# A change to a kernel

A Trainium2 kernel in raw Bass. Each change is traced through the code before it is run; then its result is given, and at the end why.

## The inputs

From the reference program:

~~~python
D_MODEL = 1024
BATCH = 1
SEQ = 512
DEPTH = 2
N_MIX_HEADS = 16
HEAD_DIM = D_MODEL // N_MIX_HEADS
N_HEADS_DIL = 6
DILATED_PAIRS = ((128, 1), (512, 4), (2048, 16))
N_HEADS_DIFF = 4
DIFF_QK_DIM = HEAD_DIM // 2
N_HEADS_SB = 6
D_MIX = (N_HEADS_DIL + N_HEADS_DIFF + N_HEADS_SB) * HEAD_DIM
IN_SIZES = (N_HEADS_DIL * HEAD_DIM,) * 3 + (N_HEADS_DIFF * 2 * DIFF_QK_DIM,) * 2 + (N_HEADS_DIFF * HEAD_DIM,) + (N_HEADS_SB * HEAD_DIM,) * 3
D_IN = sum(IN_SIZES)
D_FF = 2816
Q_BLOCK = 128
NORM_EPS = 1e-6
N_NORMS = 6
D_MIX_2 = D_MODEL
HG_WIDTH = D_MIX_2 // 2
HG_HEAD_DIM = 128
HG_HEADS = HG_WIDTH // HG_HEAD_DIM
HG_CHUNK = 64
NSA_WIDTH = D_MIX_2 - HG_WIDTH
NSA_HEAD_DIM = 64
NSA_HEADS = NSA_WIDTH // NSA_HEAD_DIM
NSA_KV_GROUPS = 2
NSA_HPG = NSA_HEADS // NSA_KV_GROUPS
CMP_BLOCK = 32
CMP_STRIDE = 16
CMP_HIDDEN = 128
SLC_BLOCK = 64
SLC_TOPK = 16
SLC_LOCAL = 2
WINDOW = 512
Q_BLOCK_2 = 64
N_BUCKETS = 32
MAX_DISTANCE = 128
ALPHA = (2.0 * DEPTH) ** 0.25
def setup_inputs(seed=0):
    out = dict(first_inputs(seed))
    for name, value in second_inputs(seed + 1).items():
        if name != "x":
            out[name + "_2"] = value
    return out
def setup_inputs(seed=0):
    import zlib
    import numpy as np
    out = dict(_drawn_inputs(seed))
    spreads = {}
    factors = {'diff_subln_gain': 3.321,
     'hg_lb_param_2': 4.544,
     'hg_norm_w_2': 8.0,
     'cmp_pos_k_2': 64.0,
     'cmp_pos_v_2': 47.011,
     'rel_bias_2': 8.0}
    for name, (base, spread) in spreads.items():
        noise = np.random.default_rng([zlib.crc32(name.encode()), seed]).standard_normal(out[name].shape)
        drawn = base * np.exp(spread * noise) if base else spread * noise
        out[name] = __import__('jax').numpy.asarray(drawn.astype(out[name].dtype))
    for name, factor in factors.items():
        out[name] = (out[name] * factor).astype(out[name].dtype)
    return out
~~~

## The kernel

This version passes the check below. Parts that the changes do not touch are left out, as marked.

~~~python
from contextlib import ExitStack
import math
import numpy as np
import concourse.bass as bass
from concourse import mybir
F32 = mybir.dt.float32
F32R = mybir.dt.float32r
BF16 = mybir.dt.bfloat16
ALU = mybir.AluOpType
ACT = mybir.ActivationFunctionType
AX_X = mybir.AxisListType.X
P = 128
S = 512
NT = S // P
# ... lines 15 to 20 left out
WIDE = KD * P
# ... lines 22 to 29 left out
DH = 64
# ... lines 31 to 34 left out
NSA = 8
# ... lines 36 to 42 left out
        self.tensor, self.width, self.at = tensor, width, 0
# ... lines 44 to 50 left out
def build(nc, t):
    ctx = ExitStack()
    with ctx:
        bank = [ctx.enter_context(nc.psum_tensor(f"bank{i}", [P, 512], F32)) for i in range(8)]
        base = -(-nc.sbuf_base // 64) * 64
        def at(name, floats, shape, dt=F32):
# ... lines 57 to 83 left out
        negR = at("negR", M + MW - 2 * P, [P, 2, P], F32R)
        acc = at("acc", M + MW, [P, S])[:, :]
        mix = at("mix", M, [P, MW])
        projT = mix[:, 0:16 * S].rearrange("p (c s) -> p c s", c=16)
        nsem = {}
        def sem(name):
            nsem[name] = ctx.enter_context(nc.semaphore(name))
            return nsem[name]
        slot_in = [sem(f"slot_in{i}") for i in range(NSLOT)]
        w_hi = sem("w_hi")
        w_lo = sem("w_lo")
        slots_done = sem("slots_done")
        xsq_ready = sem("xsq_ready")
        xsq_summed = sem("xsq_summed")
        acc_steps = sem("acc_steps")
        stat_ready = sem("stat_ready")
        g_scaled = sem("g_scaled")
        h_hi = sem("h_hi")
        gsteps = sem("gsteps")
        o_hi = sem("o_hi")
        tab_in = sem("tab_in")
        g_free = sem("g_free")
        span_in = sem("span_in")
        silu_ready = sem("silu_ready")
        sq_ready = sem("sq_ready")
        sq_used = sem("sq_used")
        ln_ready = sem("ln_ready")
        rs_ready = sem("rs_ready")
        t_ready = sem("t_ready")
        x_ready = sem("x_ready")
        h_ready = sem("h_ready")
        par_in = sem("par_in")
        par_ready = sem("par_ready")
        seq = sem("seq")
        io = sem("io")
        x_in = [sem(f"x_in{i}") for i in range(4)]
        bias_out = ctx.enter_context(nc.semaphore("bias_out"))
        r_steps = sem("r_steps")
        tp_free = sem("tp_free")
        vp_free = sem("vp_free")
        s_ready = sem("s_ready")
        p_max = sem("p_max")
        p_exp = sem("p_exp")
        p_rec = sem("p_rec")
        p_norm = sem("p_norm")
        p_second = sem("p_second")
        p_turn = sem("p_turn")
        p_back = sem("p_back")
        o_ready = sem("o_ready")
        o_taken = sem("o_taken")
        z_ready = sem("z_ready")
        z_abs = sem("z_abs")
        z_exp = sem("z_exp")
        z_ln = sem("z_ln")
        z_sp = sem("z_sp")
        z_cum = sem("z_cum")
        z_parts = sem("z_parts")
        z_w = sem("z_w")
        z_pv = sem("z_pv")
        d_sq = sem("d_sq")
        d_sum = sem("d_sum")
        d_rs = sem("d_rs")
        d_out = sem("d_out")
        y_done = sem("y_done")
        tile_done = sem("tile_done")
        early_out = sem("early_out")
        tab_first = sem("tab_first")
        tab_rest = sem("tab_rest")
        c_ready = sem("c_ready")
        x_scaled = sem("x_scaled")
        mean_out = sem("mean_out")
        mean_kept = sem("mean_kept")
        early_mid = sem("early_mid")
        shift_ready = sem("shift_ready")
        c_sq = sem("c_sq")
        c_sum = sem("c_sum")
        e_ready = sem("e_ready")
        e_sq = sem("e_sq")
        v_ready = sem("v_ready")
        var_ready = sem("var_ready")
        sub_ready = sem("sub_ready")
        w_in1 = sem("w_in1")
        win = sem("win")
        c_hid = sem("c_hid")
        c_act = sem("c_act")
        c_out = sem("c_out")
# ... lines 170 to 176 stand in the diff
        f_dve = sem("f_dve")
        k_turn = sem("k_turn")
        k_back = sem("k_back")
        suf_ready = sem("suf_ready")
        suf_exp = sem("suf_exp")
        kd_ready = sem("kd_ready")
        lf_parts = sem("lf_parts")
        dec_ready = sem("dec_ready")
        dec_exp = sem("dec_exp")
        q_dec = sem("q_dec")
        k_dec = sem("k_dec")
        a_ready = sem("a_ready")
        a_mask = sem("a_mask")
        u_ready = sem("u_ready")
        st_ready = sem("st_ready")
        ho_ready = sem("ho_ready")
        hsq = sem("hsq")
        hsum = sem("hsum")
        hrs = sem("hrs")
        hout = sem("hout")
        hmix = sem("hmix")
        silu_g = sem("silu_g")
        gate_ready = sem("gate_ready")
        sc = Layout(work, 3072)
        sq = sc.take(2 * S).rearrange("p (b s) -> p b s", b=2)
        lnv = sc.take(S)
        rs = sc.take(S)
        tmp = sc.take(2 * S).rearrange("p (b s) -> p b s", b=2)
        gnext = small[:, 344:352]
        rlog = small[:, 340:344]
        rcol = small[:, 336:340]
        NEG1, MEAN, HEAD_MEAN, NEG_FROM, IDENT, AFTER, MASK = range(7)
        onesD, blk64, negL, ident, negones = (mats[:, i, :] for i in (MEAN, HEAD_MEAN, NEG_FROM, IDENT, NEG1))
        def slot_sem(eng, n, i=0, per=0):
            eng.wait_ge(slot_in[n % NSLOT], i * (16 * per // NSLOT) + 16 * (n // NSLOT + 1))
        def landed(eng, n, i=0, per=0):
            eng.wait_ge(w_lo, i * per + (n + 1))
        spares = set()
        ahead = set()
        by_vector = set()
        def buffer_before(n):
            n -= NSLOT
            while n in spares or n in ahead:
                n -= NSLOT
            return n
        def parts_of(n, per=0):
            if per == 0 and n in spares:
                return spareH[:, :], spareL[:, :]
            if per == 0 and n in ahead:
                return aheadH[:, :], aheadL[:, :]
            return wH[:, n % NSLOT, :], wL[:, n % NSLOT, :]
        def product(eng, out, n, c0, c1, hi, lo, first, last, per=0):
            a, b = (v[:, c0:c1] for v in parts_of(n, per))
            eng.matmul(out, a, hi, start=first, stop=False)
            eng.matmul(out, a, lo, start=False, stop=False)
            return eng.matmul(out, b, hi, start=False, stop=last)
        def load(eng, n, src, width, i=0, per=0):
            if per or n >= NSLOT:
                eng.wait_ge(w_lo, i * per + (n - NSLOT + 1))
            eng.dma_start(ring[:, n % NSLOT, 0:width], src).then_inc(slot_in[n % NSLOT], 16)
        def stream(eng, layer, arr, first, count, n0, width):
            def src(k):
                return arr[bass.ds(layer, 1), bass.ds(k, 1), :, 0:width].rearrange("a b p n -> (a b p) n")
            loops = count // NSLOT
            if loops:
                with eng.Fori(0, loops) as i:
                    for k in range(NSLOT):
                        load(eng, n0 + k, src(i * NSLOT + (first + k)), width, i, NSLOT)
            for k in range(loops * NSLOT, count):
                load(eng, n0 + k, src(first + k), width)
        def stream_down(eng, layer, arr, first, n0):
            with eng.Fori(0, KD // 2) as i:
                for k in range(6):
                    w = DOWN[k % 3] * P
                    load(eng, n0 + k, arr[bass.ds(layer, 1), bass.ds(i * 6 + (first + k), 1), :, 0:w]
                         .rearrange("a b p n -> (a b p) n"), w, i, 6)
        def hi(eng, n, width=WIDE, i=0, per=0):
            if n >= total_slots[0]:
                return
            slot_sem(eng, n, i, per)
# ... lines 257 to 261 left out
        def lo(eng, n, width=WIDE, i=0, per=0):
# ... lines 263 to 274 left out
        def los(eng, a, b):
            for n in range(a, b):
                lo(eng, n, width(n))
        def add_squares(eng, r, m, i=0, per=0):
# ... lines 279 to 291 left out
        def pe_stat_out(eng, r):
            eng.wait_ge(sq_used, 8 * r + 7 + 2)
            eng.matmul(bank[6][:, :], onesD, acc, start=True, stop=False, skip_group_check=True)
            eng.wait_ge(sq_ready, 8 * r + 8)
            eng.matmul(bank[6][:, :], onesD, sq[:, 1, :], start=False, stop=True,
                       skip_group_check=True).then_inc(stat_ready, 1)
        def pe_stat_in(eng, p, columns=False):
            eng.wait_ge(xsq_summed, p + 1)
            if columns:
                for tile in range(NT):
                    eng.matmul(bank[3][:, tile:tile + 1], acc[:, tile * P:(tile + 1) * P],
                               onesD[:, 0:1], start=True, stop=True, skip_group_check=True)
            eng.matmul(bank[6][:, :], onesD, acc, start=True, stop=True).then_inc(stat_ready, 1)
        def act_root(eng, q, eps, on=6):
# ... lines 306 to 312 left out
        def act_split(eng, xr, gains, squares, third=None):
# ... lines 314 to 347 left out
        def dve_post(eng, q, n, g, third, h0=None, gains=None, b=None):
# ... lines 349 to 358 left out
        def pair_of(eng, n, h0, banks=(0, 2)):
            landed(eng, n + 1)
            for kc in range(KD):
# ... lines 362 to 364 left out
                for out, a, b in two:
                    eng.matmul(out, a, hH[:, kc, :], start=(kc == 0), stop=False, skip_group_check=True)
                    eng.matmul(out, b, hH[:, kc, :], start=False, stop=False, skip_group_check=True)
                eng.wait_ge(h_ready, h0 + kc + 1)
                for out, a, b in two:
                    mm = eng.matmul(out, a, hL[:, kc, :], start=False, stop=(kc == KD - 1), skip_group_check=True)
                    if kc == KD - 1:
                        mm.then_inc(slots_done, 1)
        def pe_ffn(eng, c, n0, h0, free, stat=None, norm=None):
# ... lines 374 to 430 left out
        def act_y(eng, r, n1, per_tile, m, i=0, per=0):
# ... lines 432 to 434 left out
        def dve_y(eng, r, m, i=0, per=0):
# ... lines 436 to 444 left out
        def act_silu(eng, c, n0, stat=None, third=False):
# ... lines 446 to 470 left out
        def pool_silu(eng, n0):
            for k in range(0 if n0 else 1, 4):
                lo(eng, n0 + 2 + k)
            with eng.Fori(1, KF // 2) as i:
                for k in range(4):
                    lo(eng, n0 + 2 + k, WIDE, i, 4)
# ... lines 477 to 479 left out
        def act_down(eng, n1, take, within=None):
# ... lines 481 to 493 left out
        def pool_down(eng, n1):
            with eng.Fori(0, KD // 2 - 1) as i:
                for s in range(6):
                    lo(eng, n1 + s + 2, WIDE, i, 6)
            for s in range(6):
                lo(eng, n1 + 3 * (KD - 2) + s + 2, WIDE)
        def act_ffn(eng, c, r, n0, q, third=False):
# ... lines 501 to 534 left out
        def pe_proj_T(eng, n0, a, z, banks, h0=None, stat=None):
# ... lines 536 to 550 left out
        T_SCALES = ([-DH ** -0.5] * 3 + [1.0] * 3 + [-32 ** -0.5] * 2 + [1.0] * 2
                    + [DH ** -0.5] * 3 + [1.0] * 3)
# ... lines 553 to 579 left out
        def pe_proj_N(eng, n0, banks, w=512, per=(2, 2, 2, 2), taken=None):
# ... lines 581 to 596 left out
        def dve_proj_N(eng, n0, banks, dst, w=512, slots=4, scale=None):
# ... lines 598 to 631 left out
        def operands(pair, g, w):
            if pair < DIL // 2:
                return QA + pair, KA + pair, g * DH, (g + 1) * DH
            lo = g * DH + w * 32
            return QB + pair - DIL // 2, KB + pair - DIL // 2, lo, lo + 32
        LAG = 3
        def pe_soft(eng):
            eng.wait_ge(tp_free, T_FIRST)
            def scores(u):
# ... lines 641 to 643 left out
                for k in range(first_map[u], len(maps)):
# ... lines 645 to 647 left out
                    q, kk, lo, hi = operands(pair, g, w)
                    if k >= 4:
                        eng.wait_ge(p_max, k - 3)
                    eng.matmul(bank[k % 4][:, 0:(i + 1) * P], projT[lo:hi, q, i * P:(i + 1) * P],
                               projT[lo:hi, kk, 0:(i + 1) * P], start=True, stop=True).then_inc(s_ready, 1)
# ... lines 653 to 664 left out
            def pv(pair):
# ... lines 666 to 668 left out
                for j in range(NT):
                    for g in range(2):
                        h = 2 * pair + g
                        mm = eng.matmul(bank[HEADS_OUT][g * DH:(g + 1) * DH, j * P:S],
                                        V1[:, j, h * DH:(h + 1) * DH], probT[:, g, j, j * P:S],
                                        start=(j == 0), stop=(j == NT - 1), skip_group_check=True)
# ... lines 675 to 805 left out
        def z_pair(eng, pair, parts=(0, 1, 3, 2)):
# ... lines 807 to 809 left out
            for a in parts:
                c0, c1 = zcols(a, a * P, S)
                for h in heads:
                    lo = (h % 2) * DH
                    eng.matmul(zb(h, a)[:, c0:c1], projT[lo:lo + DH, KC + pair, a * P:(a + 1) * P],
                               projT[lo:lo + DH, QC + pair, a * P:S], start=(a != 3), stop=False,
                               skip_group_check=True)
                for h in heads:
                    mm = eng.matmul(zb(h, a)[:, c0:c0 + P], matsb[:, 0, :], matsb[:, 1, :],
                                    start=False, stop=True, skip_group_check=True)
                    if a == 2:
                        mm.then_inc(z_ready, 1)
        def pe_stick(eng):
            def cum(h):
                for n, b in enumerate(Z_ORDER):
                    eng.wait_ge(z_parts, 8 * h + 2 * n + 2)
                    for a in range(b + 1):
                        c0, c1 = zcols(a, b * P, S)
                        for part in (spH, spL):
                            mm = eng.matmul(zb(h, a)[:, c0:c1], negR[:, 0 if a == b else 1, :],
                                            part[:, h % 2, triangle(b):triangle(b) + (NT - b) * P],
                                            start=False, stop=True, skip_group_check=True)
                mm.then_inc(z_cum, 1)
            def pv(pair):
                eng.wait_ge(z_w, 8 * (pair + 1))
                eng.wait_ge(o_taken, 5 + pair)
                for a in range(NT):
                    for h in (2 * pair, 2 * pair + 1):
                        lo = (h % 2) * DH
                        mm = eng.matmul(bank[7][lo:lo + DH, a * P:S],
                                        V1[:, a, 640 + h * DH:640 + (h + 1) * DH],
                                        wts[:, h % 2, triangle(a):triangle(a) + (NT - a) * P],
                                        start=(a == 0), stop=(a == NT - 1), skip_group_check=True)
# ... lines 843 to 927 left out
        def pe_tile(eng, out, n0, per, m, made, parts_h, parts_l, qs=None):
# ... lines 929 to 943 left out
        def pe_early1(eng, m, qs=None):
# ... lines 945 to 1019 left out
        with nc.Block() as block:
            @block.sync
            def _(sp):
# ... lines 1023 to 1031 left out
                sp.dma_start(t["row"], rows8).then_inc(w_in1, 16)
# ... lines 1033 to 1036 left out
                sp.dma_start(spread, t["row"].unsqueeze(0).broadcast_to([P, NSA, 640])).then_inc(w_in1, 16)
# ... lines 1038 to 1082 left out
        for layer in range(DEPTH):
            with nc.Block() as block:
# ... lines 1085 to 1178 left out
                def _(pool):
# ... lines 1180 to 1184 left out
                    lo(pool, n_next + 2)
            with nc.Block() as block:
                start_layer(block)
        HQ, HGT, NQ, KCM, VCM, KSL, KWI = 0, 4, 8, 12, 13, 14, 15
# ... lines 1189 to 1207 left out
        vcmp = sc.take(128)
        valid = sc.take(1)
        sc.at = -(-sc.at // 8) * 8
# ... lines 1211 to 1215 left out
        sc.at = both_at
# ... lines 1217 to 1291 left out
        def dve_windows(eng, kind):
            if kind == 0:
                eng.wait_ge(tp_free, 2)
            for dst, j, pos_ in ((winK, KCM, posk), (winV, VCM, posv))[kind:kind + 1]:
                for g in range(2):
                    lo = g * DH
                    src = projT[lo:lo + DH, j, :].rearrange("p (n i) -> p i n", i=16)
                    for odd in range(2):
                        out = dst[odd * DH:(odd + 1) * DH, :, g * NCMP:(g + 1) * NCMP]
                        for half in range(2):
                            at_pos = pos_[lo:lo + DH, 16 * half + odd:16 * half + odd + 15:2]
                            eng.tensor_tensor(out[:, 8 * half:8 * half + 8, :],
                                              src[:, odd:odd + 15:2, half:half + NCMP],
                                              at_pos.unsqueeze(2).broadcast_to([DH, 8, NCMP]),
                                              ALU.add).then_inc(win, 1)
        def pe_compress(eng):
# ... lines 1308 to 1310 left out
            for kind, (w1, src) in enumerate(((w1k, winK), (w1v, winV))):
                for i in range(16):
                    mm = eng.matmul(bank[0][:, kind * 64:kind * 64 + 2 * NCMP], w1[:, i, :], src[:, i, :],
                                    start=(i == 0), stop=(i == 15), skip_group_check=True)
            mm.then_inc(c_hid, 1)
        def pe_compress_out(eng):
            eng.wait_ge(c_act, 1)
            for g in range(2):
                eng.matmul(bank[6][g * DH:(g + 1) * DH, 0:NCMP], w2k, chid[:, 0, g * NCMP:(g + 1) * NCMP],
                           start=True, stop=True, skip_group_check=True)
            for r in range(4):
                g = r % 2
                mm = eng.matmul(bank[7][32 * r:32 * r + NCMP, 0:DH], chid[:, 1, g * NCMP:(g + 1) * NCMP], w2v,
                                start=True, stop=True, skip_group_check=True)
# ... lines 1325 to 1330 left out
        def dve_compress(eng):
            eng.wait_ge(c_out, 1)
            eng.tensor_copy(kcmp[:, 0:NCMP], bank[6][:, 0:NCMP]).then_inc(c_done, 1)
            for r in range(4):
                rows_g = slice(32 * r, 32 * r + NCMP)
                eng.tensor_copy(vcmp[rows_g, 0:DH], bank[7][rows_g, 0:DH]).then_inc(c_done, 1)
# ... lines 1337 to 1344 left out
        def act_turn(eng, j):
            eng.wait_ge(slots_done, n_in2 + T2_SLOT[j] + 1)
            p = T2_ORDER[j]
            eng.activation(projT[:, p, :], bank[turn_bank(j)][:, :], ACT.Copy,
                           scale=-DH ** -0.5 if NQ <= p < NQ + 4 else 1.0).then_inc(tp_free, 1)
        def pe_turn(eng, j, kcs=range(KD)):
# ... lines 1351 to 1403 left out
        def pe_hgrn(eng):
# ... lines 1405 to 1418 left out
            def scores(u):
# ... lines 1420 to 1424 left out
                for l in range(LEVELS):
                    eng.matmul(bank[2 + l // 4][:, (l % 4) * P:(l % 4 + 1) * P], KL[:, u % 2, l, :],
                               QR[:, u % 2, l, :], start=True, stop=True, skip_group_check=True)
                eng.matmul(bank[3][:, 3 * P:4 * P], kT[:, h, b * P:(b + 1) * P],
                           projT[:, HQ + h, b * P:(b + 1) * P], start=True, stop=True,
                           skip_group_check=True).then_inc(a_ready, 1)
# ... lines 1431 to 1445 left out
            def output(u):
# ... lines 1447 to 1451 left out
                mm = eng.matmul(o, HV[:, b, h * P:(h + 1) * P], scs[:, u % 2, :], start=True,
                                stop=(b == 0), skip_group_check=True)
                if b:
                    n = 3 * h + b - 1
                    eng.wait_ge(st_ready, n + 1)
                    mm = eng.matmul(o, ST[:, n % 4, :], QI[:, u % 4, :], start=False, stop=True,
                                    skip_group_check=True)
# ... lines 1459 to 1574 left out
        def pool_hgrn(eng):
# ... lines 1576 to 1578 left out
                    eng.wait_ge(hout, h + 1)
                    eng.wait_ge(silu_g, 4)
                    eng.tensor_tensor(full, tmp[:, h % 2, :], full, ALU.mult).then_inc(hmix, 1)
                elif part == 1:
                    eng.wait_ge(hmix, 3 * h + 1)
                    eng.tensor_copy(guH[:, HQ + h, :], full).then_inc(hmix, 1)
                else:
                    eng.wait_ge(hmix, 3 * h + 2)
                    eng.tensor_tensor(guH[:, HGT + h, :], full, guH[:, HQ + h, :], ALU.subtract).then_inc(hmix, 1)
            eng.wait_ge(k_back, 4)
            for u in range(HU + 1):
                if late2_done(u) is not None:
                    n = n_in2 + T2_SLOT[T2_EARLY + late2_done(u)] + 2
                    lo(eng, n, width(n))
                if u >= 9 and (u - 9) % NT < 3:
                    gated((u - 9) // NT, (u - 9) % NT)
            for u in range(HU + 1, HU + 8):
                if (u - 9) % NT < 3:
                    gated((u - 9) // NT, (u - 9) % NT)
        sc.at = both_at
        pslot = [sc.take(4 * S).rearrange("p (w g s) -> p w g s", w=2, g=2) for _ in range(2)]
        pslot.append(mix[:, span_at:span_at + 4 * S].rearrange("p (w g s) -> p w g s", w=2, g=2))
        probS = sc.take(4096)
        probC = projT[:, KCM:KCM + 2, :]
        pslot_c = sc.take(4 * P).rearrange("p (r m n) -> p r m n", r=2, m=2)
        st3 = sc.take(64)
        least, sums, recip = ([st3[:, 6 * (3 * k + r):6 * (3 * k + r) + 6] for r in range(3)] for k in range(3))
        pT = [probS.rearrange("p (w j s) -> p w j s", w=2, j=NT), yflat.rearrange("p (w j s) -> p w j s", w=2, j=NT)]
        NU = 4 * NT
        CMP, SLC, WIN = range(3)
        MADE = ((CMP, 0), (SLC, 1), (CMP, 1), (SLC, 0), (WIN, 1), (WIN, 0))
        READ = ((SLC, 1), (CMP, 0), (CMP, 1), (SLC, 0), (WIN, 1), (WIN, 0))
        WRITTEN = (2, 3, 3, 4, 5, 6)
        FREED = (3, 1, 3, 4, 5, 6)
        def cw(i):
            return 8 * i + 7
        def cmp_slot(u, g):
            hp, i = divmod(u, NT)
            at = 64 * (i % 2) + 32 * g
            return pslot_c[:, hp % 2, i // 2, at:at + cw(i)]
        def score_bank(w, g, m):
            if w == CMP:
                return bank[4][:, 64 * g:64 * g + m]
            return bank[2 * (w - 1) + g][:, 0:m]
        def pe_nsa(eng):
            eng.wait_ge(tp_free, 13)
            eng.wait_ge(dec_exp, 2 * HU)
            eng.wait_ge(a_mask, A_MASKS * HU)
            eng.wait_ge(hout, HG - 1)
            def scores(u):
                hp, i = divmod(u, NT)
                n = (i + 1) * P
                if i == 0:
                    eng.wait_ge(tp_free, 13 + hp)
                for o, (w, g) in enumerate(MADE):
                    lo = g * DH
                    keys = (kcmp[lo:lo + DH, 0:cw(i)], projT[lo:lo + DH, KSL, 0:n], projT[lo:lo + DH, KWI, 0:n])[w]
                    if u:
                        eng.wait_ge(p_max, 6 * (u - 1) + FREED[o])
                    if w == CMP and g == 1:
                        eng.wait_ge(s_ready, 6 * u + 1)
                    eng.matmul(score_bank(w, g, cw(i) if w == CMP else n), projT[lo:lo + DH, NQ + hp, i * P:(i + 1) * P],
                               keys, start=True, stop=True).then_inc(s_ready, 1)
            def turn(u, w):
                i = u % NT
                for g in range(2):
                    eng.wait_ge(p_norm, 4 * u + 2 * (w - 1) + g + 1)
                    if u or w == WIN:
                        eng.wait_ge(p_back, 4 * u + 2 * (w - 2) + g + 1)
                    for j in range(i + 1):
                        mm = eng.transpose(bank[5 + g][:, j * P:(j + 1) * P], pslot[u % 3][:, w - 1, g, j * P:(j + 1) * P],
                                           ident)
                    mm.then_inc(p_turn, 1)
            def turn_cmp(hp):
                eng.wait_ge(c_norm, 4 * hp + 4)
                for m in range(2):
                    mm = eng.transpose(bank[4][:, (2 + m) * P:(3 + m) * P], pslot_c[:, hp % 2, m, :], ident)
                mm.then_inc(c_turn, 1)
            def pv(hp):
                eng.wait_ge(p_back, 16 * (hp + 1))
# ... lines 1659 to 1680 stand in the diff
            scores(1)
            pe_early2(eng, 0, (0, 1, 2))
            eng.wait_ge(hout, HG)
            for u in range(NU):
                if u + 2 < NU:
                    scores(u + 2)
                if u % NT == NT - 1:
                    turn_cmp(u // NT)
                turn(u, SLC)
                if u and u % NT == 0:
                    pv(u // NT - 1)
                if u == 0:
                    pe_early2(eng, 0, (3,))
                if u == 1:
                    eng.wait_ge(early_out, 1)
                    eng.matmul(bank[7][:, :], onesD, early2(0), start=True, stop=True).then_inc(mean_out, 1)
                if u in EARLY2_AT:
                    pe_early2(eng, EARLY2_AT.index(u) + 1)
                turn(u, WIN)
            pv(NSA // 2 - 1)
        EARLY2_AT = (2, 6, 7, 10, 11, 14, 15)
        guess = sq[:, 1, :]
        EARLY_BEFORE = [1 + sum(u < 4 * (hp + 1) for u in EARLY2_AT) for hp in range(NSA // 2)]
        A2 = B2 = 4
        A2_MADE = [(hmix, 3 * h + 3) for h in range(HG)]
        B2_MADE = [(o_taken, 1 + hp) for hp in range(NSA // 2)]
        def early2(m):
            return early[:, m, :] if m < 4 else early_more[:, m - 4, :]
        def pe_early2(eng, m, qs=None):
            if m == 1:
                eng.wait_ge(mean_kept, 1)
            elif m:
                eng.wait_ge(early_out, m)
            elif qs[0] == 0:
                eng.wait_ge(hrs, 2 * HG - 1)
            for k, hp in enumerate(range(3)):
                if m == 1 + sum(u < 4 * (hp + 1) for u in EARLY2_AT):
                    eng.wait_ge(o_taken, hp + 1)
            pe_tile(eng, bank[7][:, :], n_out2, A2, m, A2_MADE, [guH[:, HQ + h, :] for h in range(HG)],
                    [guH[:, HGT + h, :] for h in range(HG)], qs)
        def dve_early2(eng, m):
            eng.wait_ge(*tile_end(n_out2, A2, m, 0))
            eng.scalar_tensor_tensor(early2(m), xT[:, m, :], ALPHA, bank[7][:, :],
                                     ALU.mult, ALU.add).then_inc(early_out, 1)
        def dve_early2_mid(eng, m):
            if m == 1:
                eng.wait_ge(mean_kept, 1)
                eng.tensor_tensor(early2(0), early2(0), guess, ALU.subtract).then_inc(early_mid, 1)
            eng.wait_ge(early_out, m + 1)
            eng.tensor_tensor(early2(m), early2(m), guess, ALU.subtract).then_inc(early_mid, 1)
            if m < KD - 1:
                eng.wait_ge(early_mid, m + 1)
                if m > 1:
                    eng.wait_ge(acc_steps, m - 1)
                eng.tensor_tensor(acc, early2(0) if m == 1 else acc, early2(m), ALU.add).then_inc(acc_steps, 1)
        def act_guess(eng):
            eng.wait_ge(mean_out, 1)
            eng.activation(guess, bank[7][:, :], ACT.Copy, scale=float(KD)).then_inc(mean_kept, 1)
        def pe_out2(eng):
            n1 = n_out2 + A2
            h, l = ([v[:, kc, :] for kc in range(HG, KD)] for v in (hH, hL))
            first = (0, 1, 2)
            for m, qs in ((0, first), (1, first), (0, (3,)), (1, (3,))) + tuple((m, None) for m in range(2, KD)):
                if qs is None:
                    eng.wait_ge(acc_steps, KD - 2 + m - 1)
                if m == KD - 1:
                    pe_tile(eng, bank[4 + m % 2][:, :], n1, B2, m, B2_MADE, h, l, (0, 1, 2))
                    pe_within(0)[1](eng)
                    qs = (3,)
                pe_tile(eng, bank[4 + m % 2][:, :], n1, B2, m, B2_MADE, h, l, qs)
        def dve_out2(eng, m):
            if m == 0:
                eng.wait_ge(early_mid, KD)
            eng.wait_ge(*tile_end(n_out2 + A2, B2, m, KD // 2))
            eng.tensor_tensor(yT[:, m, :], bank[4 + m % 2][:, :], early2(m), ALU.add).then_inc(y_done, 1)
            if m < KD - 1:
                eng.wait_ge(acc_steps, KD - 2 + m)
                eng.tensor_tensor(acc, bank[4 + m % 2][:, :], acc, ALU.add).then_inc(acc_steps, 1)
        def dve_gates(eng):
            eng.wait_ge(gate_ready, 1)
# ... lines 1761 to 1767 left out
        def dve_nsa(eng):
# ... lines 1769 to 1772 left out
            def post(u):
# ... lines 1774 to 1783 left out
                both = pslot_c[:, hp % 2, i // 2, at:at + 64].rearrange("p (g n) -> p g n", g=2)[:, :, 0:cw(i)]
                eng.tensor_tensor(both, both, recip[r].rearrange("p (g w) -> p g w", g=2)[:, :, 0:1]
                                  .broadcast_to([P, 2, cw(i)]), ALU.mult).then_inc(c_norm, 1)
# ... lines 1787 to 1791 left out
            def back_cmp(hp):
# ... lines 1793 to 1795 left out
                eng.tensor_copy(probC[:, hp % 2, 0:2 * P], bank[4][:, 2 * P:4 * P]).then_inc(c_back, 1)
# ... lines 1797 to 1799 left out
            for u in range(NU + 2):
                if u < NU:
# ... lines 1802 to 1808 left out
                    for o, (w, g) in enumerate(READ):
                        table = tab2[:, hp + 4 * g, :] if hp else early[:, 6 + g, :]
                        m = cw(i) if w == CMP else n
# ... lines 1812 to 1836 left out
        def act_nsa(eng):
            def back(u):
                hp, i = divmod(u, NT)
                for w in range(2):
                    for g in range(2):
# ... lines 1842 to 1844 left out
                        eng.activation(pT[g][:, w, 0:i + 1, i * P:(i + 1) * P],
# ... lines 1846 to 1850 left out
            for u in range(NU + 2):
                if u < NU:
                    i, r = u % NT, u % 3
                    for o, (w, g) in enumerate(READ):
                        m = cw(i) if w == CMP else (i + 1) * P
# ... lines 1856 to 1868 left out
        def dve_sum(eng, q, n1, per_tile, m, i=0, per=0):
# ... lines 1870 to 1879 left out
        def add_output(eng, m, i=0, per=0):
# ... lines 1881 to 1887 left out
        def pe_within(q):
            def shift(eng):
                eng.wait_ge(acc_steps, OUT_SUMS + SHIFT)
                eng.matmul(bank[6][:, :], onesD, acc, start=True, stop=True,
                           skip_group_check=True).then_inc(shift_ready, 1)
            def sums(eng):
# ... lines 1894 to 1897 left out
                eng.matmul(bank[6][:, :], onesD, acc if q == 0 else yT[:, KD - 2, :], start=True, stop=False,
                           skip_group_check=True)
                eng.wait_ge(c_sum, 7 * q + 7)
                eng.matmul(bank[7][:, :], onesD, sqsum, start=True, stop=False, skip_group_check=True)
            return shift, sums
        def pe_layer_norm(eng, q):
            eng.wait_ge(y_done, 8 * q + 8 + 2)
            eng.matmul(bank[6][:, :], onesD, yT[:, KD - 1, :], start=False, stop=True,
                       skip_group_check=True).then_inc(e_ready, 1)
            eng.wait_ge(c_sq, 8 * q + 8)
            eng.matmul(bank[7][:, :], onesD, sq[:, 0, :], start=False, stop=True,
                       skip_group_check=True).then_inc(v_ready, 1)
# ... lines 1910 to 2001 left out
        for layer in range(DEPTH):
            with nc.Block() as block:
# ... lines 2004 to 2134 left out
                def _(pool):
# ... lines 2136 to 2141 left out
                    lo(pool, n_next2 + 2)
# ... lines 2143 to 2151 left out
def constants():
# ... lines 2153 to 2164 left out
    mats[2] = (j // DH == k // DH) / DH
# ... lines 2166 to 2247 left out
def laid_out_2(a, w_in_2, hg_lb_param_2, hg_norm_w_2, cmp_pos_k_2, cmp_w1_k_2, cmp_w2_k_2, cmp_pos_v_2,
# ... lines 2249 to 2256 left out
    order = [h * DH + g * 4 * DH + d for h in range(4) for g in range(2) for d in range(DH)]
    for l in range(DEPTH):
# ... lines 2259 to 2266 left out
        for kind, w in (("k", cmp_w1_k_2), ("v", cmp_w1_v_2)):
            w1[kind].append(w[l].reshape(16, 2, DH, P).transpose(1, 2, 0, 3).reshape(P, -1))
# ... lines 2269 to 2278 left out
def kernel(**inputs):
# ... lines 2280 to 2286 left out
    t["row"] = nc.dram_tensor("row", (NSA, 640), F32).ap()
# ... lines 2288 to 2292 left out
~~~

## The check

Each version is built for the chip and then run in the instruction-level simulator with its race detector on. The run must end, and the outputs must be finite and agree with the reference within bounds. A version can fail by a data race, a semaphore race, a deadlock, NaN or inf, wrong values, a read of memory that it has not written, or a refusal by the build. The simulator fills memory that was never written with NaN and refuses most reads of bytes that still belong to an earlier tile.

## Change 1, to the kernel above

~~~diff
--- before.py
+++ after.py
@@ -170,7 +170,6 @@
         c_done = sem("c_done")
         c_norm = sem("c_norm")
         c_zero = sem("c_zero")
-        c_half = sem("c_half")
         c_turn = sem("c_turn")
         c_back = sem("c_back")
         f_act = sem("f_act")
@@ -1659,22 +1658,23 @@
                 eng.wait_ge(c_back, hp + 1)
                 eng.wait_ge(early_out, EARLY_BEFORE[hp])
                 o = bank[7]
+                blocks = o[:, :].rearrange("p (m r s) -> p m r s", m=2, r=2)
+                def compressed(r):
+                    for g in range(2):
+                        lo, row = g * DH, 64 * r + 32 * g
+                        mm = eng.matmul(blocks[lo:lo + DH, :, r, :], vcmp[row:row + cw(r + 2), 0:DH],
+                                        probC[row:row + cw(r + 2), hp % 2, 0:2 * P], start=(r == 0), stop=(r == 1),
+                                        skip_group_check=True)
+                    return mm
+                compressed(0)
                 for w in range(2):
                     for j in range(NT):
                         for g in range(2):
                             lo = g * DH
                             eng.matmul(o[lo:lo + DH, j * P:S], vg[:, j, w * P + lo:w * P + lo + DH],
-                                       pT[g][:, w, j, j * P:S], start=(w == 0 and j == 0), stop=False,
+                                       pT[g][:, w, j, j * P:S], start=False, stop=False,
                                        skip_group_check=True)
-                for i in (0, 2, 1, 3):
-                    if i == 1:
-                        mm.then_inc(c_half, 1)
-                        eng.wait_ge(c_half, hp + 1)
-                    for g in range(2):
-                        lo, row = g * DH, 64 * (i % 2) + 32 * g
-                        mm = eng.matmul(o[lo:lo + DH, i * P:(i + 1) * P], vcmp[row:row + cw(i), 0:DH],
-                                        probC[row:row + cw(i), hp % 2, i // 2 * P:(i // 2 + 1) * P], start=False,
-                                        stop=(i == NT - 1), skip_group_check=True)
+                mm = compressed(1)
                 mm.then_inc(o_ready, 1)
             scores(0)
             pe_hgrn_last(eng)
~~~

### Trace

1. Hunks.
Hunk 1 drops the semaphore `c_half`.
Hunk 2, in `pv(hp)`, adds the view `blocks` of `bank[7]` and the helper `compressed(r)`, which reads `vcmp` and `probC`. It calls `compressed(0)` before the `w, j, g` loop and sets that loop's `start` to False. It removes the `i in (0, 2, 1, 3)` loop with its `c_half` increment and wait, and calls `compressed(1)` last, followed by `o_ready`.

2. Index map of the view. `"p (m r s) -> p m r s"` with m=2, r=2 gives s=128 over 512 columns. Block (m, r) begins at column 256m+128r, which is block i=2m+r. For r=0 the output is columns 0:128 and 256:384 (i=0, 2). For r=1 it is 128:256 and 384:512 (i=1, 3). The moving operand `probC[..., hp % 2, 0:2 * P]` holds m=0 in columns 0:128 and m=1 in 128:256. The old code took `i // 2 * P`, which is the same m. The old row was `64 * (i % 2) + 32 * g` and the new one is `64 * r + 32 * g`. These agree for all four i.

3. Operand shapes. Output is [64, 2, 128], 256 elements per partition, inside one 2 KiB bank. Moving is [K, 256] and stationary is [K, 64]. K is `cw(2)` = 23 for r=0 and `cw(3)` = 31 for r=1, equal on both operands. Start rows are 0, 32, 64 and 96; row 96+31=127 stays within 128, and each fits in one 32-row strip. The output starts at partition 0 or 64. Partitions come from dim 0 and later steps stay within the row. Element counts match, though the output has one more dimension than the moving operand; whether the builder compares ranks is not printed and the Trainium skill does not say.

4. Wider K: do the extra rows carry zeros? For i=0 the old contraction was 7 rows and the new one is 23, so rows 7..22 (g=0) and 39..54 (g=1) of `probC` for m=0 are new reads. For i=1 the old one was 15 and the new one is 31, so rows 79..94 and 111..126 are new. For i=2 and 3 the counts are unchanged. These rows come from `pslot_c[:, hp % 2, 0, :]` transposed whole (`eng.transpose(bank[4][:, (2 + m) * P:...], pslot_c[:, hp % 2, m, :], ident)`) and copied whole by `back_cmp`. They are therefore written in `probC` before `c_back`, which `pv` awaits as `hp + 1`. Their value is that of `pslot_c` columns 7..22 and so on.

5. Who writes those columns? `cmp_slot(u, g)` ends at `at + cw(i)`, and the normalising multiply covers `[:, :, 0:cw(i)]`. For a given i, the slot (hp % 2, i // 2, at) is the same on every hp, so i=2 with 23 columns goes to m=1 and never to m=0. Trips: hp=0, i=0 writes columns 0:7 and 32:39 of m=0; hp=2, i=0 writes the same columns again; hp=3, i=3 writes 64:95 and 96:127 of m=1. Nothing printed writes the tails. The semaphore `c_zero`, declared between `c_norm` and `c_turn`, remains, but the lines that raise it are left out. The tails must hold zero for the result to be right. The name points to a clear of this slot, and no printed line contradicts it. This remains a residual risk.

6. The other factor, `vcmp`. `dve_compress` writes rows `32 * r` to `32 * r + NCMP` for r=0..3, columns 0:DH. `cw(3)` = 31 rows are already read at i=3 in the old code from 64 and 96, and 23 rows at i=2 from 0 and 32. The new rows of i=0 and i=1 are the same ones. They are finite, so zero times them is zero.

7. Start flags. `compressed(0)` has start=True for g=0 (partitions 0..63, quadrants 0, 1), then g=1 (64..127, quadrants 2, 3). The Trainium skill's PSUM page says that `first_mm` clears the bits over the whole 2 KiB bank on the quadrants written. The second start touches different quadrants, so it does not clear g=0's bits. After it, bits are set in columns 0:128 and 256:384 and clear in 128:256 and 384:512. The first `w=0, j=0` matmul writes 0:512 without start, so it adds on the set columns and overwrites on the clear ones. All 512 columns are then set. j=1 (128:512), j=2, j=3, and the w=1 pass all add. `compressed(1)` has start=False and adds on 128:256 and 384:512. Each block receives its compressed term once. The sums are right.

8. Is `bank[7]` free at the earlier start? The waits `p_back >= 16 * (hp + 1)`, `c_back >= hp + 1` and `early_out >= EARLY_BEFORE[hp]` all stay ahead of `compressed(0)`. EARLY_BEFORE is 1+1=2, 1+3=4, 1+5=6 and 1+7=8. For hp=0 at u=4, tiles m=0 and m=1 have been read out; m=1 itself waited on `mean_kept`, so the mean is out too. For hp=1 at u=8, m=2 waited `o_taken >= 1`, and `early_out` 4 comes after it. For hp=3, m=6 waited `o_taken >= 3` and `early_out` is 8. The bank is drained in each case.

9. Removed wait: what did `c_half` order? It separated row strips 0/32 (i=0, 2) from 64/96 (i=1, 3), which write the same quadrants of bank 7. The Trainium skill's PSUM page reports that two TensorE writes from different row tiles into one bank × quadrant at once raise a collision. Can they now overlap? Between `compressed(0)` and `compressed(1)` stand 2*4*2 = 16 matmuls with K=128 into the same bank. Each occupies all four row strips, including strip 0 and strip 96, so none can run beside either small group. Matmuls also start and complete in program order. The last of them streams 128 columns through all strips. Strips 0/32 are finished well before 64/96 begin.

10. Neighbours inside `compressed(r)`. g=0 (strip 0 or 64, quadrants 0-1) and g=1 (strip 32 or 96, quadrants 2-3) share the bank but not a quadrant; the page measures different quadrants as clean. Small-K followed by K=128 in one bank with no wait also stands in `z_pair`, where K=64 score matmuls precede `matsb[:, 0, :]` in the same `zb(h, a)`. Before `compressed(0)` the PE runs `turn(u, SLC)`, or for the last `pv` `turn(u, WIN)`, into banks 5 and 6, a different bank.

11. Completion. `mm = compressed(1)` returns the g=1 matmul, and `then_inc(o_ready, 1)` attaches to it. Matmuls complete in order, so g=0 is done too. There is one increment per hp, as before. No wait on `c_half` is left in any printed line, and its four increments disappear with its waits.

12. Weighing. The flags, indices, bank ownership and row-strip order close on printed lines. The riskiest new access is the read of `probC` rows 7..22 at i=0. It closes on the whole-slot transpose and copy together with the `0:cw(i)` writes, leaving only the unseen clear behind `c_zero`. A lesser doubt is a 3-D output against a 2-D moving operand. The forecast is a pass; should it fail, wrong values from an uncleared tail would be the likeliest form.

Verdict before the run: it passes the check (chance of passing: 84 in 100).

### Result

The version failed with a data race.

~~~text
PsumBankConflict: PSUM bank conflict (core 0): PE WRITE(bank7) and the earlier PE WRITE(bank7) both use PSUM bank 7, partitions 0-31, and nothing orders them: the earlier instruction is PE instruction #9757 and engine PE is only synchronized with PE instructions through #9749. PSUM collision: two Tensor Engine matmuls from different row tiles (stationary operands at SBUF partitions 0 and 64, tiling mode 32x64) write the same PSUM bank quadrant (partitions 0-63 and 0-63) without ordering. The PE array runs different row tiles of one tiling mode concurrently; on trn2 this is NRT error 1004 (PSUM_COLLISION) at 4 or more fp32 columns per matmul and silently wrong sums at 1-2 columns.
Prior Instruction I-11695 :  PE Matmult wait:S[early_out]>=2 out=[dt.float32@bank7_set:[[512, 64], [256, 2], [1, 128]]] in=[dt.float32@mix_73_set+6144:[[25552, 23], [1, 256]], dt.float32@mix_73_set+15909:[[25552, 23], [1, 64]]] start_tensor_calc=True stop_tensor_calc=False tile_size=(32, 64) tile_position=(0, 0) 
Current Instruction I-11713 :  PE Matmult out=[dt.float32@bank7_set+128:[[512, 64], [256, 2], [1, 128]]] in=[dt.float32@mix_73_set+1641472:[[25552, 31], [1, 256]], dt.float32@mix_73_set+1651237:[[25552, 31], [1, 64]]] start_tensor_calc=False stop_tensor_calc=True tile_size=(32, 64) tile_position=(64, 0) 
~~~

## Trying a fix

Both parties in the message are PE matmuls of `pv(0)`. The prior, #9757, writes `[256, 2], [1, 128]` from offset 0 with K=23 at tile position (0, 0): `compressed(0)`, g=0. The current one starts at +128 with K=31 at (64, 0): `compressed(1)`, g=0. Both write bank 7, partitions 0-63, and PE is synchronized only through #9749. The g=1 pair, rows 32 and 96, shares partitions 64-127 likewise. Removing the `c_half` increment and wait set this off. The sixteen K=128 matmuls between give queue order, which does not count as ordering between row tiles. A repair can make PE wait for completion of `compressed(0)` before `compressed(1)`. Attaching the increment to its g=1 matmul covers both g and keeps the wait late, the start flags and the merged matmuls.

~~~diff
--- before.py
+++ after.py
@@ -171,4 +171,5 @@
         c_norm = sem("c_norm")
         c_zero = sem("c_zero")
+        c_half = sem("c_half")
         c_turn = sem("c_turn")
         c_back = sem("c_back")
@@ -1667,5 +1668,5 @@
                                         skip_group_check=True)
                     return mm
-                compressed(0)
+                compressed(0).then_inc(c_half, 1)
                 for w in range(2):
                     for j in range(NT):
@@ -1675,4 +1676,5 @@
                                        pT[g][:, w, j, j * P:S], start=False, stop=False,
                                        skip_group_check=True)
+                eng.wait_ge(c_half, hp + 1)
                 mm = compressed(1)
                 mm.then_inc(o_ready, 1)
~~~

Each `pv(hp)` raises `c_half` once, before its wait for `hp + 1`, so the count fits and no deadlock arises. In-order completion brings g=0 under the g=1 increment. For the next `pv`, `pe_early2` has already waited on `o_taken`, which orders `compressed(0)` after the previous `compressed(1)`. The remaining risk was hidden by the stop: the wider K reads `probC` rows that need zeros, likely supplied by the left-out clear behind `c_zero`. That is a modest risk. Chance of passing: 86 in 100.

The patched version passed the check.

The run confirms that the completion wait removes the reported conflict and that the wider contraction gives accepted values; the patched version was not run on a chip. The patch cures the fault. It gives up the removal of `c_half`, while the merged matmuls stay. That a left-out clear behind `c_zero` supplies the zeros was a guess, marked as likely. No other printed place needs mending.

## Why change 1 failed

The deciding rule comes from the message and from the Trainium skill's page on PSUM: two TensorE writes from different row tiles of one tiling mode into one bank × quadrant need synchronization by software. Before the change, `mm.then_inc(c_half, 1)` and `eng.wait_ge(c_half, hp + 1)` supplied it.

Harm on a chip is unclear. Matmuls start and end in program order, and K=128 matmuls use every row strip, so an overlap looks unlikely. No chip run is shown.

The trace in hindsight. Step 9 went wrong. It named the exact pair and the collision rule, then closed with "so none can run beside either small group" and "Strips 0/32 are finished well before 64/96 begin". That was a timing inference from array occupancy, taken as an ordering. The printed old code showed the need: its only printed wait on `c_half` sat exactly between rows 0/32 and rows 64/96, and the new code still has both row groups writing one bank.

Step 10 does not treat the pair in the message. For g=0 beside g=1 it cites a measurement that the page gives for two different engines, not for two TensorE row tiles. The patched version still has that pair, in different quadrants, and passed. Step 5 calls the slot the same on every `hp`, but `hp % 2` alternates between two buffers; only `i // 2` and the columns stay the same. Step 12 then listed row-strip order as closed.

The widened contraction feared in step 5 and the 3-D output of step 3 both remain in the patched version, so neither fails the check. Steps 7 and 8 hold.

To carry over. When a change leaves two small-K matmuls from different row tiles of one tiling mode writing one PSUM bank × quadrant, require a wait, direct or through another engine, or an explicit drain, that orders the second after the completion of the first. Full-height matmuls issued in between do not count as that order for this checker.
